# A change to a kernel

A Trainium2 kernel in raw Bass. Each change is traced through the code before it is run; then its result is given, and at the end why.

## The inputs

From the reference program:

~~~python
D_MODEL = 1024
BATCH = 1
SEQ = 256
DEPTH = 1
DEC_BATCH = 8
DEC_SEQ = 8
PAST_LEN = 2048
PAGE_SIZE = 128
D_MIX = D_MODEL
H_A = 4
DK_A = D_MIX // 2 // H_A
DV_A = D_MIX // 2 // H_A
H_B = 4
DV_B = D_MIX // 2 // H_B
DK_B = DV_B // 2
CONV_W = 4
CONV_CH = H_A * (2 * DK_A + DV_A)
CHUNK = 64
N_EXPERTS = 32
TOP_K = 4
D_FF = D_MODEL
SWIGLU_LIMIT = 7.0
SWIGLU_ALPHA = 1.702
MOE_BLOCK = 128
PLE_DIM = 256
EPS = 1e-6
NEG = -1e30
SPLITS = (CONV_CH, H_A * DV_A, H_A, H_A,
          H_B * DK_B, H_B * DK_B, H_B * DV_B, H_B * DV_B, H_B, H_B)
IN_W = sum(SPLITS)
kernel_name = "hymba_gdn_mlstm_moe_ple_step"
~~~

The reference program's inputs, by name, type and shape:

~~~text
x_prompt: float32 [1, 256, 1024]
x_sample: float32 [8, 8, 1024]
p_prompt: float32 [1, 1, 256, 256]
p_sample: float32 [1, 8, 8, 256]
state_conv: float32 [1, 8, 3, 1536]
state_gdn: float32 [1, 8, 4, 128, 128]
state_mlstm_c: float32 [1, 8, 4, 64, 128]
state_mlstm_n: float32 [1, 8, 4, 64]
state_mlstm_m: float32 [1, 8, 4]
norm_attn_g: float32 [1, 1024]
w_in: float32 [1, 1024, 3600]
conv_w: float32 [1, 4, 1536]
gdn_a_log: float32 [1, 4]
gdn_dt_bias: float32 [1, 4]
gdn_norm_g: float32 [1, 128]
mlstm_i_bias: float32 [1, 4]
mlstm_f_bias: float32 [1, 4]
mlstm_norm_g: float32 [1, 512]
w_out: float32 [1, 1024, 1024]
norm_moe_g: float32 [1, 1024]
router_w: float32 [1, 1024, 32]
router_b: float32 [1, 32]
expert_w_gu: float32 [1, 32, 1024, 2048]
expert_b_gu: float32 [1, 32, 2048]
expert_w_down: float32 [1, 32, 1024, 1024]
expert_b_down: float32 [1, 32, 1024]
norm_ple_g: float32 [1, 1024]
ple_gate_w: float32 [1, 1024, 1024]
ple_w: float32 [1, 256, 1024]
final_norm_g: float32 [1024]
~~~

## The kernel

This version passes the check below. Parts that the changes do not touch are left out, as marked.

~~~python
from contextlib import ExitStack
import concourse.bass as bass
# ... lines 3 to 8 stand in the diff
P = 128
D = 1024
KD = D // P
FF = 1024
H = 4
DK = 128
# ... lines 15 to 17 left out
NSEQ = 8
LS = 8
TP = 256
NTOK = TP + NSEQ * LS
ROWS = [128, 128, 64]
OFF = [0, 128, 256]
NE = 32
# ... lines 25 to 28 left out
LIMIT = 7.0
ALPHA = 1.702
SL = 64
NOV = 24
NB = NE + NOV
# ... lines 34 to 40 stand in the diff
C_Z, C_AB, C_QB, C_VB, C_OB, C_IF = 1536, 2048, 2056, 2568, 3080, 3592
def bc(ap, axis, n):
    v = ap.unsqueeze(axis)
    shape = list(v.shape)
    shape[axis] = n
    return v.to_broadcast(shape)
def build(nc, a, o):
    with ExitStack() as ctx:
        sems = {}
        def sb(name, shape, dt=F32):
            return ctx.enter_context(nc.sbuf_tensor(name, shape, dt))
        def sem(name):
# ... lines 53 to 67 stand in the diff
        upto_s = sb("upto_s", [64, 64])
        before = sb("before", [P, P])
# ... lines 70 to 80 left out
        iota_s = sb("iota_s", [P, SL])
        prow = sb("prow", [77, P])
        pcol = sb("pcol", [P, 77])
        bc16 = sb("bc16", [P, 16])
# ... lines 85 to 103 left out
        nst = sb("nst", [P, 4, 3])
# ... lines 105 to 111 stand in the diff
        posb = sb("posb", [P, 3, NB])
# ... lines 113 to 120 stand in the diff
        def take(n):
# ... lines 122 to 134 left out
        wple = ring[:, 0:4 * SLOTW].rearrange("p (k n) -> p k n", k=KD)
        fgain = ring[:, 4 * SLOTW:4 * SLOTW + D]
        srow = ring[:, 10 * SLOTW:11 * SLOTW]
        xs = XS[:, :, :].rearrange("p t d -> p (t d)")
# ... lines 139 to 145 left out
        M_DG, M_P, M_S, M_ST, M_KW = B_P1, B_A, B_T, B_W, B_Y
        M_NUM = scf[:, 8 * 512:8 * 512 + H * 129].rearrange("p (h v) -> p h v", h=H)
        e_at = 0
        def etake(n):
            nonlocal e_at
# ... lines 151 to 166 stand in the diff
        pw = scf[:, 0:3 * D].rearrange("p (t d) -> p t d", t=3)
        gsc = [scf[:, 3 * D + 512 * i:3 * D + 512 * (i + 1)] for i in range(2)]
        szf = szo[:, :, :].rearrange("p c t -> p (c t)")
        plw = szf[:, 0:2048].rearrange("p (k n) -> p k n", k=2)
# ... lines 171 to 174 left out
        p_in = [a["p_prompt"].rearrange("o b t d -> (o b t) d"), a["p_sample"].rearrange("o b t d -> (o b t) d")]
# ... lines 176 to 178 left out
        w_in = a["w_in"].rearrange("o (k p) n -> p (o k) n", p=P)
        w_out = a["w_out"].rearrange("o (k p) n -> p (o k) n", p=P)
        w_gu = a["expert_w_gu"].rearrange("o e (k p) n -> (o e) p k n", p=P)
# ... lines 182 to 194 stand in the diff
        block = ctx.enter_context(nc.Block())
        @block.sync
        def _(sp):
            for t in range(3):
                sp.dma_start(X[0:ROWS[t], t, :], tok_dram(x_in, t)).then_inc(sem("x_in"), 16)
            rows = [("norm_attn_g", 0, 8), ("norm_moe_g", 8, 8), ("norm_ple_g", 16, 8), ("conv_w", 24, 48),
                    ("gdn_norm_g", 72, 1), ("mlstm_norm_g", 73, 4)]
            for name, r, n in rows:
                src = a[name].rearrange("o w (c p) -> (o w c) p", p=P) if name == "conv_w" else \
# ... lines 204 to 215 stand in the diff
                if g >= 2:
                    sp.wait_ge(sem("proj"), sum(x < g - 1 for x, _ in PROD))
                sp.dma_start(wbuf[g % 2], w_in[:, :, c0:c0 + 512]).then_inc(sem(f"group_in{g % 2}"), 16)
                if g == 1:
                    sp.wait_ge(sem("consts1"), 1)
# ... lines 221 to 227 stand in the diff
                            sp.dma_start(Cs[:, s, q, DK:DK + 1], a["state_mlstm_n"][0, s, 2 * q:2 * q + 2, :]
                                         .rearrange("h (k u) -> (h k) u", u=1)).then_inc(sem("C_in"), 16)
                    sp.dma_start(rbias[:, :], a["router_b"].to_broadcast([P, NE])).then_inc(sem("rw_in"), 16)
# ... lines 231 to 253 left out
            for s in range(NSEQ):
                store(o["gdn_s"][0, s].rearrange("h k v -> k h v"), S[:, s, :, :])
                for q in range(2):
                    store(o["c_s"][0, s, 2 * q:2 * q + 2].rearrange("h k v -> (h k) v"), Cs[:, s, q, 0:DK])
# ... lines 258 to 278 stand in the diff
            sp.wait_ge(sem("out"), 16 * nout)
        @block.gpsimd
        def _(pool):
            n = [0]
            def link(ins):
                n[0] += 1
                ins.then_inc(sem("pool_chain"), 1)
                pool.wait_ge(sem("pool_chain"), n[0])
            def keep(ap, pattern, base, cm, fill, op=ALU.is_ge):
                link(nc.gpsimd.affine_select(out=ap, in_=ap, compare_op=op, fill=fill, base=base, pattern=pattern,
                                             channel_multiplier=cm))
            def fill(ap, v):
                link(nc.gpsimd.memset(ap, v))
# ... lines 292 to 340 left out
            for l in range(7):
                s = 1 << l
                nb = P // (2 * s)
                v = lvl[:, l, :].rearrange("p (b x) -> p b x", b=nb)[:, :, s:2 * s]
# ... lines 345 to 350 stand in the diff
            pool.wait_ge(sem("xsT"), 6)
            for i, c in enumerate(order):
# ... lines 353 to 355 left out
                nc.gpsimd.tensor_tensor(XS[:, i % 2, 0:NTOK], qkv[:, c, :], qkv[:, c, :], ALU.mult).then_inc(sem("sq"), 1)
# ... lines 357 to 360 left out
            for t in range(3):
                for i in range(2):
# ... lines 363 to 368 stand in the diff
        @block.tensor
        def _(pe):
            mm = nc.tensor.matmul
            turn = nc.tensor.transpose
            def bank(b, R, h, w):
                return PB[b][0:R, h * P:h * P + w]
# ... lines 375 to 387 stand in the diff
                    R = ROWS[t]
                    pe.wait_ge(sem("xs"), 3 * nth + t + 1)
                    for hb in range(2):
                        i = 2 * t + hb
                        if i >= 2:
                            pe.wait_ge(sem("xT"), 6 * nth + i - 1)
                        for k in range(4):
                            c = 4 * hb + k
                            last = turn(PB[b0 + i % 2][:, k * P:k * P + R], XS[0:R, t, c * P:c * P + P], ident[0:R, 0:R])
# ... lines 397 to 403 stand in the diff
                for k in range(KD):
# ... lines 405 to 407 left out
            for j, (g, c) in enumerate(PROD):
# ... lines 409 to 413 left out
                for k in range(KD):
# ... lines 415 to 417 left out
                    else:
# ... lines 419 to 425 stand in the diff
                    pe.wait_ge(sem("nrm_out"), i - 1)
                mm(PB[1 + i % 2][:, 0:NTOK], ones[:], XS[:, i % 2, 0:NTOK], start=True, stop=True).then_inc(sem("nrm"), 1)
            pe.wait_ge(sem("cnew"), 1)
            pe.wait_ge(sem("proj_out"), len(PROD))
            for c in range(NCH):
# ... lines 431 to 433 left out
                turn(bank(4, 27, c % 4, P), SC[:, 14, 27 * c:27 * c + 27], ident[:]).then_inc(sem("cnewT"), 1)
# ... lines 435 to 441 left out
                .then_inc(sem("cum"), 1)
# ... lines 443 to 447 left out
            for t in range(3):
# ... lines 449 to 470 left out
                pe.wait_ge(sem("A"), t + 1)
# ... lines 472 to 496 left out
                if t == 1:
                    for h in range(H):
                        mm(bank(7, R, h, P), B_WT[:, h, 0:R], Sp[:, h, :], start=True, stop=True)
                    for h in range(H):
# ... lines 501 to 507 stand in the diff
# ... lines 508 to 609 left out
                    pe.wait_ge(sem("x1"), i - 3)
# ... lines 611 to 613 left out
                last.then_inc(sem("x1_ps"), 1)
            turn_x(1, 4)
            pe.wait_ge(sem("xT"), 12)
            pe.wait_ge(sem("x1"), 6)
# ... lines 618 to 623 left out
            last.then_inc(sem("lg_ps"), 1)
# ... lines 625 to 630 left out
# ... lines 631 to 687 stand in the diff
                    last = turn(PB[k][:, OFF[t]:OFF[t] + R], ptk[0:R, t, P * k:P * k + P], ident[0:R, 0:R])
            last.then_inc(sem("pT_ps"), 1)
            pe.wait_ge(sem("pT"), 1)
            for i in range(6):
# ... lines 692 to 698 left out
# ... lines 699 to 705 stand in the diff
# ... lines 706 to 712 left out
        def _(act):
            A = nc.scalar.activation
            n = [0]
            def link(ins):
                n[0] += 1
                ins.then_inc(sem("act_chain"), 1)
                act.wait_ge(sem("act_chain"), n[0])
# ... lines 720 to 728 left out
            A(pcol[:, :], PB[0][:, 0:77], ACT.Copy).then_inc(sem("pcol"), 1)
            act.wait_ge(sem("rows_used"), 1)
            for w in range(CW - 1):
                last = A(xc[:, :, XCW + w::XCS], PB[1][:, 0:24 * NCH].rearrange("p (c s w) -> p c s w", c=NCH, w=CW - 1)[:, :, :, w],
# ... lines 733 to 740 stand in the diff
            A(coef[:, 0:4], bc16[:, 0:4], ACT.Exp).then_inc(sem("expg"), 1)
# ... lines 742 to 801 left out
            act.wait_ge(sem("cum"), 1)
            A(egx[:].rearrange("p s g -> p (s g)"), PB[0][:, 64:128], ACT.Exp).then_inc(sem("expx"), 1)
            for t in range(3):
# ... lines 805 to 808 left out
                A(ms[0:R, t, EINT:EMT + 1, :], ms[0:R, t, EINT:EMT + 1, :], ACT.Exp).then_inc(sem("mexp"), 1)
                A(M_P[0:R, :, 0:R], M_P[0:R, :, 0:R], ACT.Exp).then_inc(sem("pexp"), 1)
                act.wait_ge(sem("warg"), t + 1)
                A(ms[0:R, t, WL:FT + 1, :], ms[0:R, t, WL:FT + 1, :], ACT.Exp).then_inc(sem("wexp"), 1)
            for t in range(3):
                act.wait_ge(sem("x1"), 2 * t + 2)
                if t == 0:
                    act.wait_ge(sem("xs_free"), 1)
# ... lines 817 to 833 stand in the diff
# ... lines 834 to 837 left out
            for i in range(6):
                t, m = i // 2, i % 2
                act.wait_ge(sem("pw_ps"), i + 1)
                A(pw[0:ROWS[t], t, 512 * m:512 * m + 512], PB[2 + i % 2][0:ROWS[t], :], ACT.Copy).then_inc(sem("pw"), 1)
# ... lines 842 to 851 left out
        def _(dve):
            V = nc.vector
            n = [0]
            def link(ins):
                n[0] += 1
                ins.then_inc(sem("dve_chain"), 1)
                dve.wait_ge(sem("dve_chain"), n[0])
            def tell(ins, name, by=1):
                ins.then_inc(sem(name), by)
# ... lines 861 to 866 left out
                    tell(V.tensor_scalar(XS[0:R, t, :], X[0:R, t, :], nst[0:R, 2, t:t + 1], None, ALU.mult), "xs")
            def xT_out(nth, gain, b0):
                for i in range(6):
                    t, hb = i // 2, i % 2
                    R = ROWS[t]
                    dve.wait_ge(sem("xsT"), 6 * nth + i + 1)
                    src = PB[b0 + i % 2][:, :].rearrange("p (k x) -> p k x", k=4)[:, :, 0:R]
# ... lines 874 to 876 left out
# ... lines 877 to 883 stand in the diff
            V.tensor_tensor(igc[:, :, :], g16[:, :, 8:12], bc(bc16[:, 8:12], 1, 3), ALU.add)
# ... lines 885 to 895 left out
            dve.wait_ge(sem("rows_out"), 1)
            L = XC - (CW - 1)
# ... lines 898 to 922 left out
            dve.wait_ge(sem("cum"), 1)
# ... lines 924 to 936 left out
            for t in range(3):
# ... lines 938 to 959 left out
                tell(V.tensor_tensor(B_A[0:R, :, 0:R], ps(5, R), bc(beta[0:R, t, :], 2, R), ALU.mult), "A")
# ... lines 961 to 1015 left out
                tell(V.tensor_tensor(M_DG[0:R, :, 0:R], bc(ident[0:R, 0:R], 1, H), bc(igc[0:R, t, :], 2, R), ALU.mult), "diag")
# ... lines 1017 to 1023 stand in the diff
# ... lines 1024 to 1115 left out
                dve.wait_ge(sem("x1_ps"), i + 1)
                dst = X[0:R, t, 512 * m2:512 * m2 + 512]
                tell(V.tensor_tensor(dst, dst, PB[i % 4][0:R, :], ALU.add), "x1")
            norm(1)
            xT_out(1, 8, 4)
            dve.wait_ge(sem("lg_ps"), 1)
# ... lines 1122 to 1143 left out
            dve.wait_ge(sem("lexp"), 1)
# ... lines 1145 to 1151 stand in the diff
            link(V.scalar_tensor_tensor(posb[0:64, 2, 0:NE], PB[1][0:64, 64:96], 1.0, M_[0:64, 2, :], ALU.add, ALU.mult))
            link(V.memset(posb[64:128, 2, 0:NE], 0.0))
            link(V.tensor_scalar(posb[:, :, 0:NE], posb[:, :, 0:NE], -1.0, None, ALU.add))
            cnt, nov, cum, first = t1[0], t1[1], t1[2], t1[3]
            link(V.tensor_copy(cnt, PB[1][:, 96:96 + NE]))
            link(V.tensor_scalar(nov, cnt, float(SL), None, ALU.is_gt))
            for k in range(2, -(-NTOK // SL)):
# ... lines 1159 to 1165 stand in the diff
            link(V.tensor_reduce(ej, tb[0], AX, ALU.add))
# ... lines 1167 to 1171 left out
            for t in range(3):
                for src, dst in ((posb, posb), (gateb, gateb)):
# ... lines 1174 to 1225 stand in the diff
                t, m2 = i // 2, i % 2
# ... lines 1227 to 1230 left out
                dst = X[0:R, t, 512 * m2:512 * m2 + 512]
                tell(V.tensor_tensor(dst, dst, gsc[i % 2][0:R, :], ALU.add), "x3")
                if m2 == 1:
# ... lines 1234 to 1240 stand in the diff
        "state_mlstm_m", "norm_attn_g", "w_in", "conv_w", "gdn_a_log", "gdn_dt_bias", "gdn_norm_g", "mlstm_i_bias",
# ... lines 1242 to 1258 left out
    for name, shape in _OUTS:
# ... lines 1260 to 1263 left out
~~~

## The check

Each version is built for the chip and then run in the instruction-level simulator with its race detector on. The run must end, and the outputs must be finite and agree with the reference within bounds. A version can fail by a data race, a semaphore race, a deadlock, NaN or inf, wrong values, a read of memory that it has not written, or a refusal by the build. The simulator fills memory that was never written with NaN and refuses most reads of bytes that still belong to an earlier tile.

## Change 1, to the kernel above

~~~diff
--- before.py
+++ after.py
@@ -3,6 +3,7 @@
 from concourse import mybir
 F32 = mybir.dt.float32
 I32 = mybir.dt.int32
+F32R = mybir.dt.float32r
 ALU = mybir.AluOpType
 ACT = mybir.ActivationFunctionType
 AX = mybir.AxisListType.X
@@ -34,7 +35,10 @@
 SLOTW = 2048
 NGU = 8
 NDN = 4
-NSLOT = NGU + NDN
+NCK = NGU + NDN
+NRAW = 6
+NHI = 4
+NSLOT = 12
 XCW = CW - 1 + TP
 XCS = CW - 1 + LS
 XC = XCW + NSEQ * XCS
@@ -53,15 +57,19 @@
             if name not in sems:
                 sems[name] = ctx.enter_context(nc.semaphore(name))
             return sems[name]
-        ring = sb("ring", [P, NSLOT * SLOTW])
+        def twin(name, shape):
+            with nc.sbuf_tensor(name, shape, F32) as plain:
+                pass
+            return plain, sb(name + "_r", shape, F32R)
+        ring, ring_r = twin("ring", [P, NSLOT * SLOTW])
         X = sb("X", [P, 3, D])
-        XS = sb("XS", [P, 3, D])
+        XS, XH_r = twin("XS", [P, 3, D])
         xT = sb("xT", [P, KD, NTOK])
         szo = sb("szo", [P, 8, NTOK])
         qm = sb("qm", [P, H, NTOK])
         kp = sb("kp", [P, 2, NTOK])
         va = sb("va", [P, 3, H, DK + 1])
-        SC = sb("SC", [P, 15, H * P])
+        SC, SC_r = twin("SC", [P, 15, H * P])
         ident = sb("ident", [P, P])
         ones = sb("ones", [P, P])
         upto = sb("upto", [P, P])
@@ -105,7 +113,7 @@
         mhalf = sb("mhalf", [P, 1])
         epsc = sb("epsc", [P, 2])
         bgu = sb("bgu", [P, 16, NE])
-        bdn = sb("bdn", [P, KD, NE])
+        twoI = sb("twoI", [P, SL])
         w16 = sb("w16", [P, KD, 16])
         rw = sb("rw", [P, KD, NE])
         lg = sb("lg", [P, 3, NE])
@@ -113,8 +121,8 @@
         gateb = sb("gateb", [P, 3, NB])
         etabf = sb("etabf", [P, NB])
         etab = sb("etab", [P, NB], I32)
-        ntotf = sb("ntotf", [P, 1])
-        ntot = sb("ntot", [P, 1], I32)
+        ntotf = sb("ntotf", [P, 2])
+        ntot = sb("ntot", [P, 2], I32)
         MPREV, MCUM, MT, MNEW, DEN, RDEN, EINT, EMT, WL, FT = range(10)
         PB = [ctx.enter_context(nc.psum_tensor(f"bank{i}", [P, 512], F32)) for i in range(8)]
         at = 0
@@ -151,16 +159,26 @@
             e_at += n
             assert e_at <= 15 * 512
             return scf[:, e_at - n:e_at]
-        SEL = etake(3 * SL).rearrange("p (t s) -> p t s", t=3)
-        SELG = etake(3 * SL).rearrange("p (t s) -> p t s", t=3)
-        SELT = etake(3 * P)
-        xg = etake(KD * SL).rearrange("p (k s) -> p k s", k=KD)
+        scr = SC_r[:, :, :].rearrange("p b x -> p (b x)")
+        etake(3 * SL)
+        SEL_r = scr[:, e_at - 3 * SL:e_at].rearrange("p (t s) -> p t s", t=3)
+        SELG = etake(3 * P).rearrange("p (t h s) -> p t h s", t=3, h=2)
+        SELT = etake(NTOK)
+        etake(KD * P)
+        xg_r = scr[:, e_at - KD * P:e_at].rearrange("p (k s) -> p k s", k=KD)
+        ag = etake(KD * P).rearrange("p (k h s) -> p k h s", k=KD, h=2)
+        ag_r = scr[:, e_at - KD * P:e_at].rearrange("p (k h s) -> p k h s", k=KD, h=2)
+        hS = etake(2 * FF)
         gt = etake(KD * SL).rearrange("p (k s) -> p k s", k=KD)
         ut = etake(KD * SL).rearrange("p (k s) -> p k s", k=KD)
         sg = etake(KD * SL).rearrange("p (k s) -> p k s", k=KD)
         act_t = etake(KD * SL).rearrange("p (k s) -> p k s", k=KD)
-        ye = etake(KD * SL).rearrange("p (k s) -> p k s", k=KD)
-        yT = etake(D)
+        gT = etake(NTOK)
+        yS = qm[:, :, :].rearrange("p c t -> p (c t)")[:, 0:D]
+        bdr = xT[:, :, :].rearrange("p c t -> p (c t)")[0:NE, 0:D]
+        XH = XS
+        XL, XL_r = (x[:, 10 * SLOTW:10 * SLOTW + 3 * D].rearrange("p (t d) -> p t d", t=3) for x in (ring, ring_r))
+        mgain = ring[:, 10 * SLOTW + 3 * D:10 * SLOTW + 4 * D]
         tb = [scf[:, 1024 * i:1024 * i + NOV * NE].rearrange("p (j e) -> p j e", j=NOV) for i in range(4)]
         t3 = [scf[:, 4096 + 128 * i:4096 + 128 * i + 3 * NE].rearrange("p (t e) -> p t e", t=3) for i in range(10)]
         t1 = [scf[:, 6144 + 64 * i:6144 + 64 * i + NE] for i in range(12)]
@@ -182,13 +200,25 @@
         w_dn = a["expert_w_down"].rearrange("o e (k p) n -> (o e) p k n", p=P)
         def slot(c):
             return ring[:, c * SLOTW:(c + 1) * SLOTW]
+        def raw(c):
+            return slot(NHI + c % NRAW)
+        def raw_r(c):
+            return ring_r[:, (NHI + c % NRAW) * SLOTW:(NHI + c % NRAW + 1) * SLOTW]
+        def hi(c):
+            return slot(c % NHI)
+        def hi_r(c):
+            return ring_r[:, (c % NHI) * SLOTW:(c % NHI + 1) * SLOTW]
         def load_chunk(eng, e, c):
             if c < NGU:
-                src, dst = w_gu[e, :, c, :], slot(c)
+                src, dst = w_gu[e, :, c, :], raw(c)
             else:
                 k = 2 * (c - NGU)
-                src, dst = w_dn[e, :, k:k + 2, :], slot(c).rearrange("p (k n) -> p k n", k=2)
-            eng.dma_start(dst, src).then_inc(sem(f"w_full{c}"), 16)
+                src, dst = w_dn[e, :, k:k + 2, :], raw(c).rearrange("p (k n) -> p k n", k=2)
+            eng.dma_start(dst, src).then_inc(sem(f"w_full{c % NRAW}"), 16)
+        POOL_LO = [2, 5, 8]
+        def lo_count(b, c):
+            mine = POOL_LO if c in POOL_LO else [x for x in range(NCK) if x not in POOL_LO]
+            return sem("lo_pool" if c in POOL_LO else "lo_dve"), len(mine) * b + mine.index(c) + 1
         GROUPS = [("k", 512), ("q", 0), ("v", 1024), ("qkb", C_QB), ("vb", C_VB), ("z", C_Z), ("ob", C_OB)]
         NG = len(GROUPS)
         PROD = [(g, c) for g in range(NG) for c in range(3 if GROUPS[g][0] == "vb" else 4)]
@@ -204,12 +234,11 @@
                     a[name].rearrange("o (c p) -> (o c) p", p=P)
                 sp.dma_start(prow[r:r + n, :], src).then_inc(sem("params_in"), 16)
             for i, name in enumerate(["gdn_a_log", "gdn_dt_bias", "mlstm_i_bias", "mlstm_f_bias"]):
-                sp.dma_start(bc16[:, 4 * i:4 * i + 4], a[name].to_broadcast([P, 4])).then_inc(sem("bc_in"), 16)
-            sp.dma_start(w16[:, :, 0:8], w_in[:, :, C_AB:C_AB + 8]).then_inc(sem("w16_in"), 16)
-            sp.dma_start(w16[:, :, 8:16], w_in[:, :, C_IF:C_IF + 8]).then_inc(sem("w16_in"), 16)
+                sp.dma_start(bc16[:, 4 * i:4 * i + 4], a[name].to_broadcast([P, 4])).then_inc(sem("small_in"), 16)
+            sp.dma_start(w16[:, :, 0:8], w_in[:, :, C_AB:C_AB + 8]).then_inc(sem("small_in"), 16)
+            sp.dma_start(w16[:, :, 8:16], w_in[:, :, C_IF:C_IF + 8]).then_inc(sem("small_in"), 16)
             sp.dma_start(srow[0:24, 0:1536], a["state_conv"].rearrange("o b w c -> (o b w) c")).then_inc(sem("rows_in"), 16)
             sp.dma_start(srow[32:64, 0:2048], a["expert_b_gu"].rearrange("o e n -> (o e) n")).then_inc(sem("rows_in"), 16)
-            sp.dma_start(srow[64:96, 0:1024], a["expert_b_down"].rearrange("o e n -> (o e) n")).then_inc(sem("rows_in"), 16)
             for g, (_, c0) in enumerate(GROUPS):
                 if g == 1:
                     sp.wait_ge(sem("rows_used"), 1)
@@ -221,7 +250,7 @@
                     for s in range(NSEQ):
                         sp.dma_start(S[:, s, :, :], a["state_gdn"][0, s].rearrange("h k v -> k h v")).then_inc(sem("S_in"), 16)
                         sp.dma_start(ms[LS * s:LS * s + LS, 2, MPREV, :], a["state_mlstm_m"][0, s:s + 1, :].to_broadcast([LS, H]))\
-                            .then_inc(sem("m_in"), 16)
+                            .then_inc(sem("S_in"), 16)
                         for q in range(2):
                             sp.dma_start(Cs[:, s, q, 0:DK], a["state_mlstm_c"][0, s, 2 * q:2 * q + 2].rearrange("h k v -> (h k) v"))\
                                 .then_inc(sem("C_in"), 16)
@@ -258,21 +287,28 @@
                     store(o["n_s"][0, s, 2 * q:2 * q + 2].rearrange("h (k u) -> (h k) u", u=1), Cs[:, s, q, DK:DK + 1])
             sp.wait_ge(sem("out"), 16 * nout)
             sp.wait_ge(sem("x1"), 6)
-            for c in range(NSLOT):
+            sp.nop().then_inc(sem("ring_free"), 1)
+            sp.dma_start(mgain, a["norm_moe_g"].to_broadcast([P, D])).then_inc(sem("mgain_in"), 16)
+            for c in range(NRAW):
                 load_chunk(sp, 0, c)
-            sp.dma_start(plw, a["ple_w"].rearrange("o (k p) n -> p (o k) n", p=P)).then_inc(sem("plw_in"), 16)
+            sp.dma_start(plw, a["ple_w"].rearrange("o (k p) n -> p (o k) n", p=P)).then_inc(sem("p_in"), 16)
             for t in range(3):
                 sp.dma_start(ptk[0:ROWS[t], t, :], tok_dram(p_in, t)).then_inc(sem("p_in"), 16)
+            sp.wait_ge(sem("lg_ps"), 1)
+            sp.dma_start(bdr, a["expert_b_down"].rearrange("o e n -> (o e) n")).then_inc(sem("bdr_in"), 16)
+            for c in range(NRAW, NCK):
+                sp.wait_ge(sem("w_used"), c - NRAW + 1)
+                load_chunk(sp, 0, c)
             sp.wait_ge(sem("tables"), 1)
             total = sp.value_load(ntot[0:1, 0:1], min_val=NE, max_val=NB - 1)
             with sp.Fori(1, total) as b:
                 e = sp.value_load(etab[0:1, bass.ds(b, 1)], min_val=0, max_val=NE - 1)
-                for c in range(NSLOT):
-                    sp.wait_ge(sem("w_used"), NSLOT * b - NSLOT + c + 1)
+                for c in range(NCK):
+                    sp.wait_ge(sem("w_used"), NCK * b + (c - NRAW + 1))
                     load_chunk(sp, e, c)
             sp.wait_ge(sem("moe_done"), 1)
-            sp.dma_start(wple, a["ple_gate_w"].rearrange("o (k p) n -> p (o k) n", p=P)).then_inc(sem("wple_in"), 16)
-            sp.dma_start(fgain, a["final_norm_g"].rearrange("(o d) -> o d", o=1).to_broadcast([P, D])).then_inc(sem("fg_in"), 16)
+            sp.dma_start(wple, a["ple_gate_w"].rearrange("o (k p) n -> p (o k) n", p=P)).then_inc(sem("last_in"), 16)
+            sp.dma_start(fgain, a["final_norm_g"].rearrange("(o d) -> o d", o=1).to_broadcast([P, D])).then_inc(sem("last_in"), 16)
             for t in range(3):
                 sp.wait_ge(sem("y_ready"), t + 1)
                 store(y_out[0][OFF[t]:OFF[t] + P, :] if t < 2 else y_out[1], X[0:ROWS[t], t, :])
@@ -345,6 +381,9 @@
                 fill(v, 1.0)
                 keep(v, [[-2 * s, nb], [0, s]], 0, 1, 0.0)
                 keep(v, [[2 * s, nb], [0, s]], s - 1, -1, 0.0)
+            fill(twoI[:], 0.0)
+            for hh in range(2):
+                keep(twoI[:], [[-1, SL]], -SL * hh, 1, 1.0, ALU.not_equal)
             link(nc.gpsimd.iota(iota_i[:], [[1, SL]], base=0, channel_multiplier=0))
             nc.gpsimd.tensor_copy(iota_s[:], iota_i[:]).then_inc(sem("consts2"), 1)
             order = [4, 5, 6, 7, 0, 1, 2, 3]
@@ -363,6 +402,25 @@
                     R = ROWS[t]
                     rsqrt("hms", 2 * t + i + 1, "hrs", ms[0:R, t, 10 + i, :], st[0:R, t, i, :])
             rsqrt("ms", 2, "rs", nst[:, 2, :], nst[:, 1, :])
+            pool.wait_ge(sem("mgain_in"), 16)
+            for t in range(3):
+                R = ROWS[t]
+                pool.wait_ge(sem("xs"), 3 + t + 1)
+                nc.gpsimd.tensor_tensor(XL[0:R, t, :], XS[0:R, t, :], mgain[0:R, :], ALU.mult).then_inc(sem("xgain"), 1)
+            for t in range(3):
+                R = ROWS[t]
+                pool.wait_ge(sem("XH"), t + 1)
+                nc.gpsimd.tensor_tensor(XL_r[0:R, t, :], XL[0:R, t, :], XH[0:R, t, :], ALU.subtract).then_inc(sem("XL"), 1)
+            def low(b, c):
+                pool.wait_ge(sem("hi"), NCK * b + c + 1)
+                nc.gpsimd.tensor_tensor(raw_r(c), raw(c), hi(c), ALU.subtract).then_inc(sem("lo_pool"), 1)
+            pool.wait_ge(sem("tables"), 1)
+            total = pool.value_load(ntot[0:1, 0:1], min_val=NE, max_val=NB - 1)
+            for c in POOL_LO:
+                low(0, c)
+            with pool.Fori(1, total) as b:
+                for c in POOL_LO:
+                    low(b, c)
             rsqrt("ms", 3, "rs", nst[:, 2, :], nst[:, 1, :])
             for t in range(3):
                 rsqrt("ms", 4 + t, "rs", nst[0:ROWS[t], 2, t:t + 1], nst[0:ROWS[t], 1, t:t + 1])
@@ -375,13 +433,11 @@
             pe.wait_ge(sem("consts0"), 1)
             pe.wait_ge(sem("params_in"), 16 * 6)
             turn(PB[0][:, 0:77], prow[:, :], ident[0:77, 0:77]).then_inc(sem("pcolT"), 1)
-            pe.wait_ge(sem("rows_in"), 16 * 3)
+            pe.wait_ge(sem("rows_in"), 16 * 2)
             for c in range(NCH):
                 turn(PB[1][:, 24 * c:24 * c + 24], srow[0:24, c * P:c * P + P], ident[0:24, 0:24])
             for c in range(16):
-                turn(PB[2][:, NE * c:NE * c + NE], srow[32:64, c * P:c * P + P], ident[32:64, 32:64])
-            for c in range(KD):
-                last = turn(PB[3][:, NE * c:NE * c + NE], srow[64:96, c * P:c * P + P], ident[64:96, 64:96])
+                last = turn(PB[2][:, NE * c:NE * c + NE], srow[32:64, c * P:c * P + P], ident[32:64, 32:64])
             last.then_inc(sem("rows_used"), 1)
             def turn_x(nth, b0):
                 for t in range(3):
@@ -397,7 +453,7 @@
                         last.then_inc(sem("xsT"), 1)
             turn_x(0, 4)
             pe.wait_ge(sem("xT"), 6)
-            pe.wait_ge(sem("w16_in"), 32)
+            pe.wait_ge(sem("small_in"), 96)
             pe.wait_ge(sem("pcol"), 1)
             for t in range(3):
                 R = ROWS[t]
@@ -419,7 +475,7 @@
                         last = mm(PB[4 + j % 4][:, 0:NTOK], w[:, k, c * P:c * P + P], xT[:, k, :],
                                   start=(k == 0), stop=(k == KD - 1))
                 last.then_inc(sem("proj"), 1)
-            pe.wait_ge(sem("rows_out"), 3)
+            pe.wait_ge(sem("rows_out"), 2)
             for i in range(8):
                 pe.wait_ge(sem("sq"), i + 1)
                 if i >= 2:
@@ -501,7 +557,7 @@
                         last = mm(bank(6, R, h, P), qkv[:, h, tk], Sp[:, h, :], start=True, stop=True)
                     last.then_inc(sem("wqS_ps"), 1)
                 if t == 2:
-                    pe.wait_ge(sem("S_in"), 16 * NSEQ)
+                    pe.wait_ge(sem("S_in"), 32 * NSEQ)
                     for h in range(H):
                         for s in range(NSEQ):
                             c = 64 * h + LS * s
@@ -631,57 +687,95 @@
             for u in range(3):
                 last = mm(PB[1][:, 96:96 + NE], ones[0:ROWS[u], :], t3[0][0:ROWS[u], u, :], start=(u == 0), stop=(u == 2))
             last.then_inc(sem("pos_ps"), 1)
+            pe.wait_ge(sem("gates"), 1)
+            for t in range(3):
+                last = turn(PB[2][0:NE, OFF[t]:OFF[t] + ROWS[t]], gateb[0:ROWS[t], t, 0:NE], ident[0:ROWS[t], 0:ROWS[t]])
+            last.then_inc(sem("gT_ps"), 1)
+            pe.wait_ge(sem("gT"), 1)
+            pe.wait_ge(sem("bdr_in"), 16)
+            for i in range(6):
+                t, n = i // 2, i % 2
+                if i >= 2:
+                    pe.wait_ge(sem("x1"), 6 + i - 1)
+                mm(PB[4 + n][0:ROWS[t], :], gT[0:NE, OFF[t]:OFF[t] + ROWS[t]], bdr[:, 512 * n:512 * n + 512],
+                   start=True, stop=True).then_inc(sem("x1_ps"), 1)
             def gather(b):
                 pe.wait_ge(sem("sel"), b + 1)
                 for k in range(KD):
-                    for t in range(3):
-                        R = ROWS[t]
-                        last = mm(PB[0][:, SL * k:SL * k + SL], XS[0:R, t, P * k:P * k + P], SEL[0:R, t, :],
-                                  start=(k == 0 and t == 0), stop=(t == 2), skip_group_check=True)
-                last.then_inc(sem("xg_ps"), 1)
+                    for part, src in enumerate((XH_r, XL_r)):
+                        for t in range(3):
+                            R = ROWS[t]
+                            at0 = P * (k % 4) + SL * part
+                            last = mm(PB[6 + k // 4][:, at0:at0 + SL], src[0:R, t, P * k:P * k + P], SEL_r[0:R, t, :],
+                                      start=(k % 4 == 0 and part == 0 and t == 0), stop=(t == 2), skip_group_check=True)
+                    if k % 4 == 3:
+                        last.then_inc(sem("xg_ps"), 1)
+            def turn_select(b):
+                pe.wait_ge(sem("yS"), 2 * b + 2)
+                pe.wait_ge(sem("selg"), b + 1)
+                for t in range(3):
+                    R = ROWS[t]
+                    last = mm(PB[4][:, OFF[t]:OFF[t] + R], SELG[0:R, t, :, :].rearrange("p h s -> p (h s)"), ident[0:R, 0:R],
+                              start=True, stop=True)
+                last.then_inc(sem("selT_ps"), 1)
+            def scatter(b, gathers):
+                pe.wait_ge(sem("selT"), b + 1)
+                for i in range(6):
+                    t, n = i // 2, i % 2
+                    if i == 4:
+                        pe.wait_ge(sem("xg"), 2 * gathers)
+                    mm(PB[[4, 5, 2, 3, 6, 7][i]][0:ROWS[t], :], SELT[:, OFF[t]:OFF[t] + ROWS[t]], yS[:, 512 * n:512 * n + 512],
+                       start=True, stop=True).then_inc(sem("x2_ps"), 1)
+            def chunk(b, c, last_c, lhs, out):
+                s_, v = lo_count(b, c)
+                pe.wait_ge(sem("hi"), NCK * b + c + 1)
+                rows_ = 1 if c < NGU else 2
+                width = SLOTW // rows_
+                for kk in range(rows_):
+                    for part, w in enumerate((hi_r(c), raw_r(c))):
+                        if part == 1 and kk == 0:
+                            pe.wait_ge(s_, v)
+                        for n in range(width // 512):
+                            first = (c in (0, NGU)) and kk == 0 and part == 0
+                            last = mm(PB[out + n][:, :], lhs(rows_ * (c if c < NGU else c - NGU) + kk),
+                                      w[:, width * kk + 512 * n:width * kk + 512 * n + 512],
+                                      start=first, stop=(c == last_c and kk == rows_ - 1 and part == 1), skip_group_check=True)
+                last.then_inc(sem("w_used"), 1)
+            def expert(b, first):
+                pe.wait_ge(sem("xg"), 2 * b + 2)
+                for c in range(NGU):
+                    chunk(b, c, NGU - 1, lambda k: xg_r[:, k, :], 0)
+                gather(b + 1)
+                if not first:
+                    turn_select(b - 1)
+                pe.wait_ge(sem("hS"), 2 * b + 2)
+                for m in range(2 * KD):
+                    last = mm(PB[m // 8][:, SL * (m % 8):SL * (m % 8) + SL], hS[:, P * m:P * m + P], twoI[:, :],
+                              start=(m % 8 == 0), stop=True, skip_group_check=True)
+                    if m % 8 == 7:
+                        last.then_inc(sem("hT_ps"), 1)
+                if not first:
+                    scatter(b - 1, b + 2)
+                    pe.wait_ge(sem("x2"), 6 * b - 4)
+                pe.wait_ge(sem("act"), b + 1)
+                for c in range(NGU, NCK):
+                    chunk(b, c, NCK - 1, lambda k: ag_r[:, k, :, :].rearrange("p h s -> p (h s)"), 4)
+                if not first:
+                    pe.wait_ge(sem("x2"), 6 * b)
+            pe.wait_ge(sem("XL"), 3)
+            pe.wait_ge(sem("x1"), 12)
             pe.wait_ge(sem("tables"), 1)
             total = pe.value_load(ntot[0:1, 0:1], min_val=NE, max_val=NB - 1)
             gather(0)
-            with pe.Fori(0, total) as b:
-                pe.wait_ge(sem("xg"), b + 1)
-                for k in range(KD):
-                    pe.wait_ge(sem(f"w_full{k}"), 16 * b + 16)
-                    for m in range(16):
-                        last = mm(PB[1 + m // 8][:, SL * (m % 8):SL * (m % 8) + SL], slot(k)[:, P * m:P * m + P], xg[:, k, :],
-                                  start=(k == 0 and m % 8 == 0), stop=(k == KD - 1), skip_group_check=True)
-                    last.then_inc(sem("w_used"), 1)
-                gather(b + 1)
-                pe.wait_ge(sem("selg"), b + 1)
-                for t in range(3):
-                    out, src, one = PB[6][0:SL, OFF[t]:OFF[t] + ROWS[t]], SELG[0:ROWS[t], t, :], ident[0:ROWS[t], 0:ROWS[t]]
-                    last = mm(out, src, one, start=True, stop=True) if t == 0 else turn(out, src, one)
-                last.then_inc(sem("selT_ps"), 1)
-                pe.wait_ge(sem("act"), b + 1)
-                for c in range(NDN):
-                    pe.wait_ge(sem(f"w_full{NGU + c}"), 16 * b + 16)
-                    for kk in range(2):
-                        k = 2 * c + kk
-                        for m in range(KD):
-                            last = mm(PB[3][:, SL * m:SL * m + SL], slot(NGU + c)[:, D * kk + P * m:D * kk + P * m + P], act_t[:, k, :],
-                                      start=(k == 0 and m == 0), stop=(k == KD - 1), skip_group_check=True)
-                    last.then_inc(sem("w_used"), 1)
-                pe.wait_ge(sem("ye"), b + 1)
-                for m in range(KD):
-                    out = PB[4 + m // 4][0:SL, P * (m % 4):P * (m % 4) + P]
-                    last = mm(out, ye[:, m, :], ident[:], start=True, stop=True) if m == 0 else turn(out, ye[:, m, :], ident[:])
-                last.then_inc(sem("yT_ps"), 1)
-                pe.wait_ge(sem("yT"), b + 1)
-                for i in range(6):
-                    t, n = i // 2, i % 2
-                    R = ROWS[t]
-                    if i >= 2:
-                        pe.wait_ge(sem("x2"), 6 * b + i - 1)
-                    mm(PB[6 + n][:, :], SELT[0:SL, OFF[t]:OFF[t] + P], yT[0:SL, 512 * n:512 * n + 512],
-                       start=True, stop=True).then_inc(sem("x2_ps"), 1)
-                pe.wait_ge(sem("x2"), 6 * b + 6)
+            expert(0, True)
+            with pe.Fori(1, total) as b:
+                expert(b, False)
+            last_b = pe.value_load(ntot[0:1, 1:2], min_val=NE - 1, max_val=NB - 2)
+            turn_select(last_b)
+            scatter(last_b, last_b + 2)
+            pe.wait_ge(sem("x2"), 6 * total)
             nc.tensor.nop().then_inc(sem("moe_done"), 1)
-            pe.wait_ge(sem("p_in"), 48)
-            pe.wait_ge(sem("plw_in"), 16)
+            pe.wait_ge(sem("p_in"), 64)
             for t in range(3):
                 R = ROWS[t]
                 for k in range(2):
@@ -699,7 +793,7 @@
                 last.then_inc(sem("pw_ps"), 1)
             turn_x(2, 4)
             pe.wait_ge(sem("xT"), 18)
-            pe.wait_ge(sem("wple_in"), 16)
+            pe.wait_ge(sem("last_in"), 32)
             for i in range(6):
                 t, n = i // 2, i % 2
                 R = ROWS[t]
@@ -733,8 +827,7 @@
                          ACT.Copy)
             last.then_inc(sem("rows_out"), 1)
             A(bgu[:].rearrange("p c e -> p (c e)"), PB[2][:, :], ACT.Copy).then_inc(sem("rows_out"), 1)
-            A(bdn[:].rearrange("p c e -> p (c e)"), PB[3][:, 0:KD * NE], ACT.Copy).then_inc(sem("rows_out"), 1)
-            act.wait_ge(sem("bc_in"), 64)
+            act.wait_ge(sem("small_in"), 96)
             act.wait_ge(sem("zabs"), 1)
             link(A(z8[:].rearrange("p t g -> p (t g)"), t8[:].rearrange("p t g -> p (t g)"), ACT.Exp, scale=-1.0))
             A(beta[:], g16[:, :, 4:8], ACT.Exp, scale=-1.0).then_inc(sem("expg"), 1)
@@ -817,17 +910,56 @@
                 squares(t, XS[:, t, :]).then_inc(sem("ss"), 1)
             act.wait_ge(sem("larg"), 1)
             A(t3[1][:, :, :], t3[1][:, :, :], ACT.Exp).then_inc(sem("lexp"), 1)
+            for t in range(3):
+                act.wait_ge(sem("xgain"), t + 1)
+                act.wait_ge(sem("xsT"), 6 + 2 * t + 2)
+                A(XH_r[0:ROWS[t], t, :], XL[0:ROWS[t], t, :], ACT.Copy).then_inc(sem("XH"), 1)
+            act.wait_ge(sem("gT_ps"), 1)
+            A(gT[0:NE, :], PB[2][0:NE, 0:NTOK], ACT.Copy).then_inc(sem("gT"), 1)
+            def gathered(b):
+                act.wait_ge(sem("xg_ps"), 2 * b + 1)
+                A(xg_r[:, 0:4, :].rearrange("p k s -> p (k s)"), PB[6][:, :], ACT.Copy).then_inc(sem("xg"), 1)
+            def high(b, c):
+                act.wait_ge(sem(f"w_full{c % NRAW}"), 32 * b + 16 * (c // NRAW) + 16)
+                if not (type(b) is int and b == 0 and c < NHI):
+                    act.wait_ge(sem("w_used"), NCK * b + (c - NHI + 1))
+                A(hi_r(c), raw(c), ACT.Copy).then_inc(sem("hi"), 1)
+            def take_y(b):
+                act.wait_ge(sem("w_used"), NCK * b + NCK)
+                for n in range(2):
+                    A(yS[:, 512 * n:512 * n + 512], PB[4 + n][:, :], ACT.Copy).then_inc(sem("yS"), 1)
+            def take_select(b):
+                act.wait_ge(sem("selT_ps"), b + 1)
+                A(SELT, PB[4][:, 0:NTOK], ACT.Copy).then_inc(sem("selT"), 1)
+            def expert(b, first):
+                for c in range(NHI):
+                    high(b, c)
+                if not first:
+                    take_y(b - 1)
+                for c in range(NHI, NGU):
+                    high(b, c)
+                act.wait_ge(sem("w_used"), NCK * b + NGU)
+                A(hS[:, 0:512], PB[0][:, :], ACT.Copy)
+                A(hS[:, 512:1024], PB[1][:, :], ACT.Copy).then_inc(sem("hS"), 1)
+                high(b, 8)
+                if not first:
+                    take_select(b - 1)
+                gathered(b + 1)
+                high(b, 9)
+                act.wait_ge(sem("gt"), b + 1)
+                A(sg, gt, ACT.Sigmoid, scale=ALPHA).then_inc(sem("sig"), 1)
+                high(b, 10)
+                high(b, 11)
+            act.wait_ge(sem("ring_free"), 1)
             act.wait_ge(sem("tables"), 1)
             total = act.value_load(ntot[0:1, 0:1], min_val=NE, max_val=NB - 1)
-            with act.Fori(0, total) as b:
-                act.wait_ge(sem("selT_ps"), b + 1)
-                A(SELT[0:SL, 0:NTOK], PB[6][0:SL, 0:NTOK], ACT.Copy).then_inc(sem("selT"), 1)
-                act.wait_ge(sem("gt"), b + 1)
-                A(sg, gt, ACT.Sigmoid, scale=ALPHA).then_inc(sem("sig"), 1)
-                act.wait_ge(sem("yT_ps"), b + 1)
-                A(yT[0:SL, 0:512], PB[4][0:SL, :], ACT.Copy)
-                link_last = A(yT[0:SL, 512:1024], PB[5][0:SL, :], ACT.Copy)
-                link_last.then_inc(sem("yT"), 1)
+            gathered(0)
+            expert(0, True)
+            with act.Fori(1, total) as b:
+                expert(b, False)
+            last_b = act.value_load(ntot[0:1, 1:2], min_val=NE - 1, max_val=NB - 2)
+            take_y(last_b)
+            take_select(last_b)
             act.wait_ge(sem("moe_done"), 1)
             for t in range(3):
                 squares(t, XS[:, t, :]).then_inc(sem("ss"), 1)
@@ -877,7 +1009,7 @@
             dve.wait_ge(sem("pcol"), 1)
             xT_out(0, 0, 4)
             dve.wait_ge(sem("g16_ps"), 1)
-            dve.wait_ge(sem("bc_in"), 64)
+            dve.wait_ge(sem("small_in"), 96)
             V.tensor_copy(g16[:, 0:2, :].rearrange("p t g -> p (t g)"), PB[0][:, 0:32])
             link(V.tensor_copy(g16[0:64, 2, :], PB[0][0:64, 32:48]))
             V.tensor_tensor(gl8[:, :, 0:4], g16[:, :, 0:4], bc(bc16[:, 4:8], 1, 3), ALU.add)
@@ -1017,7 +1149,7 @@
                 if t == 1:
                     V.tensor_copy(m(MPREV), ms[:, 0, MNEW, :])
                 if t == 2:
-                    dve.wait_ge(sem("m_in"), 16 * NSEQ)
+                    dve.wait_ge(sem("S_in"), 32 * NSEQ)
                 dve.wait_ge(sem("C_ps"), t + 1)
                 Cps = PB[4][0:R, 0:4 * R].rearrange("p (h x) -> p h x", h=H)
                 link(V.tensor_tensor(M_P[0:R, :, 0:R], Cps, bc(nL, 1, H), ALU.add))
@@ -1145,7 +1277,8 @@
             link(V.tensor_tensor(E_, E_, M_, ALU.mult))
             link(V.tensor_reduce(c5, E_, AX, ALU.add))
             link(V.reciprocal(c5, c5))
-            link(V.tensor_tensor(gateb[:, :, 0:NE], E_, bc(c5, 2, NE), ALU.mult))
+            tell(V.tensor_tensor(gateb[:, :, 0:NE], E_, bc(c5, 2, NE), ALU.mult), "gates")
+            dve.wait_ge(sem("gates"), 1)
             dve.wait_ge(sem("pos_ps"), 1)
             link(V.scalar_tensor_tensor(posb[:, 0:2, 0:NE], PB[1][:, 0:64].rearrange("p (t e) -> p t e", t=2), 1.0, M_[:, 0:2, :],
                                         ALU.add, ALU.mult))
@@ -1159,7 +1292,8 @@
                 link(V.scalar_tensor_tensor(nov, cnt, float(SL * k), nov, ALU.is_gt, ALU.add))
             link(V.tensor_tensor_scan(cum, ones[:, 0:NE], nov, 0.0, ALU.mult, ALU.add))
             link(V.tensor_tensor(first, cum, nov, ALU.subtract))
-            link(V.tensor_scalar(ntotf[:], cum[:, NE - 1:NE], float(NE), None, ALU.add))
+            V.tensor_scalar(ntotf[:, 0:1], cum[:, NE - 1:NE], float(NE), None, ALU.add)
+            link(V.tensor_scalar(ntotf[:, 1:2], cum[:, NE - 1:NE], float(NE - 1), None, ALU.add))
             V.tensor_copy(ntot[:], ntotf[:])
             ej, fj, sj = scf[:, 7480:7480 + NOV], scf[:, 7510:7510 + NOV], scf[:, 7540:7540 + NOV]
             link(V.tensor_tensor(tb[0], bc(iota_s[:, 0:NOV], 2, NE), bc(cum, 1, NOV), ALU.is_ge))
@@ -1174,52 +1308,94 @@
                     link(V.tensor_tensor(tb[1], tb[0], bc(src[:, t, 0:NE], 1, NOV), ALU.mult))
                     link(V.tensor_reduce(dst[:, t, NE:NB], tb[1], AX, ALU.add))
                 link(V.tensor_tensor(posb[:, t, NE:NB], posb[:, t, NE:NB], sj, ALU.subtract))
-            V.memset(SELT[:, NTOK:3 * P], 0.0)
             V.tensor_copy(etabf[:, 0:NE], iota_s[:, 0:NE])
             link(V.tensor_scalar(etabf[:, NE:NB], ej, float(NE - 1), None, ALU.min))
             tell(V.tensor_copy(etab[:], etabf[:]), "tables")
             dve.wait_ge(sem("tables"), 1)
+            for i in range(6):
+                t, m2 = i // 2, i % 2
+                R = ROWS[t]
+                dve.wait_ge(sem("x1_ps"), 6 + i + 1)
+                dst = X[0:R, t, 512 * m2:512 * m2 + 512]
+                V.tensor_tensor(dst, dst, PB[4 + m2][0:R, :], ALU.add).then_inc(sem("x1"), 1)
+            dve.wait_ge(sem("x1"), 12)
             def select(b):
                 for t in range(3):
-                    ins = V.tensor_scalar(SEL[:, t, :], iota_s[:], posb[:, t, bass.ds(b, 1)], None, ALU.is_equal)
+                    ins = V.tensor_scalar(SEL_r[:, t, :], iota_s[:], posb[:, t, bass.ds(b, 1)], None, ALU.is_equal)
                 tell(ins, "sel")
+            def select_gated(b):
+                for t in range(3):
+                    ins = V.tensor_scalar(SELG[:, t, :, :], bc(iota_s[:], 1, 2), posb[:, t, bass.ds(b, 1)], gateb[:, t, bass.ds(b, 1)],
+                                          ALU.is_equal, ALU.mult)
+                tell(ins, "selg")
             def gathered(b):
-                dve.wait_ge(sem("xg_ps"), b + 1)
-                tell(V.tensor_tensor(xg, PB[0][:, :].rearrange("p (k s) -> p k s", k=KD), bc(pcol[:, 8:16], 2, SL), ALU.mult), "xg")
+                dve.wait_ge(sem("xg_ps"), 2 * b + 2)
+                V.tensor_copy(xg_r[:, 4:8, :].rearrange("p k s -> p (k s)"), PB[7][:, :]).then_inc(sem("xg"), 1)
+            def low(b, c):
+                if c not in POOL_LO:
+                    dve.wait_ge(sem("hi"), NCK * b + c + 1)
+                    V.tensor_tensor(raw_r(c), raw(c), hi(c), ALU.subtract).then_inc(sem("lo_dve"), 1)
+            def add_y(b, i):
+                t, m2 = i // 2, i % 2
+                R = ROWS[t]
+                dve.wait_ge(sem("x2_ps"), 6 * b + i + 1)
+                dst = X[0:R, t, 512 * m2:512 * m2 + 512]
+                V.tensor_tensor(dst, dst, PB[[4, 5, 2, 3, 6, 7][i]][0:R, :], ALU.add).then_inc(sem("x2"), 1)
+            def expert(b, first):
+                e = dve.value_load(etab[0:1, bass.ds(b, 1)], min_val=0, max_val=NE - 1)
+                low(b, 0)
+                low(b, 1)
+                select(b + 1)
+                if not first:
+                    select_gated(b - 1)
+                for c in range(2, NGU):
+                    low(b, c)
+                dve.wait_ge(sem("w_used"), NCK * b + NGU)
+                V.tensor_copy(hS[:, 1024:1536], PB[2][:, :])
+                V.tensor_copy(hS[:, 1536:2048], PB[3][:, :]).then_inc(sem("hS"), 1)
+                low(b, 8)
+                gathered(b + 1)
+                low(b, 9)
+                bias = lambda c0: bgu[:, c0:c0 + 8, bass.ds(e, 1)].to_broadcast([P, 8, SL])
+                dve.wait_ge(sem("hT_ps"), 2 * b + 1)
+                V.tensor_tensor(gt, PB[0][:, :].rearrange("p (k s) -> p k s", k=KD), bias(0), ALU.add).then_inc(sem("lp"), 1)
+                dve.wait_ge(sem("lp"), 6 * b + 1)
+                V.tensor_scalar(gt, gt, LIMIT, None, ALU.min).then_inc(sem("gt"), 1)
+                dve.wait_ge(sem("hT_ps"), 2 * b + 2)
+                V.tensor_tensor(ut, PB[1][:, :].rearrange("p (k s) -> p k s", k=KD), bias(8), ALU.add).then_inc(sem("lp"), 1)
+                dve.wait_ge(sem("lp"), 6 * b + 2)
+                V.tensor_scalar(ut, ut, LIMIT, -LIMIT, ALU.min, ALU.max).then_inc(sem("lp"), 1)
+                dve.wait_ge(sem("lp"), 6 * b + 3)
+                dve.wait_ge(sem("gt"), b + 1)
+                V.scalar_tensor_tensor(ut, ut, 1.0, gt, ALU.add, ALU.mult).then_inc(sem("lp"), 1)
+                dve.wait_ge(sem("lp"), 6 * b + 4)
+                dve.wait_ge(sem("sig"), b + 1)
+                V.tensor_tensor(act_t, ut, sg, ALU.mult).then_inc(sem("lp"), 1)
+                dve.wait_ge(sem("lp"), 6 * b + 5)
+                V.tensor_copy(ag_r[:, :, 0, :], act_t).then_inc(sem("lp"), 1)
+                dve.wait_ge(sem("lp"), 6 * b + 6)
+                V.tensor_tensor(ag_r[:, :, 1, :], act_t, ag[:, :, 0, :], ALU.subtract).then_inc(sem("act"), 1)
+                if not first:
+                    add_y(b - 1, 0)
+                    add_y(b - 1, 1)
+                low(b, 10)
+                if not first:
+                    add_y(b - 1, 2)
+                    add_y(b - 1, 3)
+                low(b, 11)
+                if not first:
+                    add_y(b - 1, 4)
+                    add_y(b - 1, 5)
             total = dve.value_load(ntot[0:1, 0:1], min_val=NE, max_val=NB - 1)
             select(0)
             gathered(0)
-            with dve.Fori(0, total) as b:
-                e = dve.value_load(etab[0:1, bass.ds(b, 1)], min_val=0, max_val=NE - 1)
-                select(b + 1)
-                for t in range(3):
-                    ins = V.tensor_scalar(SELG[:, t, :], iota_s[:], posb[:, t, bass.ds(b, 1)], gateb[:, t, bass.ds(b, 1)],
-                                          ALU.is_equal, ALU.mult)
-                tell(ins, "selg")
-                dve.wait_ge(sem("w_used"), NSLOT * b + NGU)
-                bias = lambda c0: bgu[:, c0:c0 + 8, bass.ds(e, 1)].to_broadcast([P, 8, SL])
-                V.tensor_tensor(gt, PB[1][:, :].rearrange("p (k s) -> p k s", k=KD), bias(0), ALU.add).then_inc(sem("lp"), 1)
-                dve.wait_ge(sem("lp"), 4 * b + 1)
-                V.tensor_scalar(gt, gt, LIMIT, None, ALU.min).then_inc(sem("gt"), 1)
-                V.tensor_tensor(ut, PB[2][:, :].rearrange("p (k s) -> p k s", k=KD), bias(8), ALU.add).then_inc(sem("lp"), 1)
-                dve.wait_ge(sem("lp"), 4 * b + 2)
-                V.tensor_scalar(ut, ut, LIMIT, -LIMIT, ALU.min, ALU.max).then_inc(sem("lp"), 1)
-                dve.wait_ge(sem("lp"), 4 * b + 3)
-                dve.wait_ge(sem("gt"), b + 1)
-                V.scalar_tensor_tensor(ut, ut, 1.0, gt, ALU.add, ALU.mult).then_inc(sem("lp"), 1)
-                dve.wait_ge(sem("lp"), 4 * b + 4)
-                dve.wait_ge(sem("sig"), b + 1)
-                V.tensor_tensor(act_t, ut, sg, ALU.mult).then_inc(sem("act"), 1)
-                gathered(b + 1)
-                dve.wait_ge(sem("w_used"), NSLOT * b + NSLOT)
-                V.tensor_tensor(ye, PB[3][:, :].rearrange("p (k s) -> p k s", k=KD),
-                                bdn[:, :, bass.ds(e, 1)].to_broadcast([P, KD, SL]), ALU.add).then_inc(sem("ye"), 1)
-                for i in range(6):
-                    t, m2 = i // 2, i % 2
-                    R = ROWS[t]
-                    dve.wait_ge(sem("x2_ps"), 6 * b + i + 1)
-                    dst = X[0:R, t, 512 * m2:512 * m2 + 512]
-                    V.tensor_tensor(dst, dst, PB[6 + m2][0:R, :], ALU.add).then_inc(sem("x2"), 1)
+            expert(0, True)
+            with dve.Fori(1, total) as b:
+                expert(b, False)
+            last_b = dve.value_load(ntot[0:1, 1:2], min_val=NE - 1, max_val=NB - 2)
+            select_gated(last_b)
+            for i in range(6):
+                add_y(last_b, i)
             norm(2)
             xT_out(2, 16, 4)
             for i in range(6):
@@ -1234,7 +1410,7 @@
                     dve.wait_ge(sem("ss"), 9 + t + 1)
                     tell(V.tensor_scalar(nst[0:R, 1, t:t + 1], nst[0:R, 0, t:t + 1], 1.0 / D, EPS, ALU.mult, ALU.add), "ms")
                     dve.wait_ge(sem("rs"), 3 + t + 1)
-                    dve.wait_ge(sem("fg_in"), 16)
+                    dve.wait_ge(sem("last_in"), 32)
                     tell(V.scalar_tensor_tensor(X[0:R, t, :], X[0:R, t, :], nst[0:R, 2, t:t + 1], fgain[0:R, :],
                                                 ALU.mult, ALU.mult), "y_ready")
 _INS = ["x_prompt", "x_sample", "p_prompt", "p_sample", "state_conv", "state_gdn", "state_mlstm_c", "state_mlstm_n",
~~~

### Trace

1. Hunks in order.
   - F32R is added. NSLOT stays 12, split by NHI=4 and NRAW=6.
   - `twin` makes F32 and F32R names for ring, XS and SC. `bdn` leaves, `twoI` enters, `ntot` and `ntotf` widen to 2.
   - The SC carve-up is new; yS sits in qm, bdr in xT, XL and mgain in ring slots 10-11.
   - raw, hi and lo_count helpers appear; `w_full` shrinks to six.
   - `bc_in`+`w16_in` become `small_in`, `m_in` joins `S_in`, `plw_in` joins `p_in`, `wple_in`+`fg_in` become `last_in`.
   - SP gets ring_free, the mgain and bdr loads, and a six-deep chunk queue.
   - Pool makes twoI, XL and three low parts per expert.
   - PE gets the bias matmuls, split gather, token-major expert, hT and a scatter delayed by one trip.
   - ACT and DVE get the matching XH, hi, hS, yS, SELT, low and add work.

2. Space and aliases. `with nc.sbuf_tensor(...) as plain: pass` frees the bytes, then `sb(name + "_r", ...)` takes the same shape and width at once, so both names cover one range. bdn's 1024 bytes per partition leave and twoI's 256 enter, so SBUF shrinks.
   SC carve in words: SEL 0-192, SELG to 576, SELT to 896, xg to 1920, ag to 2944, hS to 4992, gt 5504, ut 6016, sg 6528, act_t 7040, gT 7360, below 7680.

3. gT is written while routing scratch is live. Does it overlap? tb ends by 4096, t3 by 5344, t1 by 6912, and ej starts at 7480. gT at 7040-7360 misses all. The other carves are written after `tables`.

4. Merged semaphores. small_in receives 4+2 DMAs = 96, and all three waiters ask 96. S_in receives 8+8 = 256 = 32*8, asked in full by PE and DVE. p_in gets 64 and last_in 32, both asked in full. rows_in is 32 and rows_out 2. No printed wait accepts a partial sum of a merged group. An S_in wait in left-out lines cannot be ruled out.

5. XH and XL. Pool waits mgain_in and `xs` 3+t+1, writes XL. ACT waits xgain t+1 and xsT 6+2t+2, so both readers of XS finished before XH_r overwrites it. Pool waits XH t+1 and writes XL_r in place. PE waits `XL` 3 before gather(0). At t=2 only 64 rows are written, and gather reads `[0:R]`.

6. Bias path. PE transposes gateb after `gates` into PB2; ACT copies to gT; bdr loads after lg_ps, the last printed xT reader. The matmuls use PB4/5: i=2 waits x1>=7, the first add; i=5 waits 10, whose fourth add drained PB5. DVE waits x1_ps 7..12. DVE gets there after `tables`, whose inputs precede this on PE, so no cycle.
   The sum of gate times bias over experts equals the old per-expert bias under the gate.

7. Chunk loads. Chunk c takes raw slot c%6 (ring 4-9). SP at trip b waits w_used 12b+c-5, the count after the slot's previous chunk. b=1, c=0: 7, which is chunk 6 of expert 0. w_full0 reaches 32b+16 for c=0 and 32b+32 for c=6; c=6 is issued only after chunk 0 was used, so two in-flight DMAs never share it. This respects the Trainium skill's DMA warning about shared completion semaphores.

8. hi and lo. hi slot c%4 is rewritten by ACT after w_used 12b+c-3: c=4, b=0 asks 1, chunk 0. Low parts: Pool 2,5,8 gives 3b+1..3; DVE order 0,1,3,4,6,7,9,10,11 matches `mine.index(c)`. PE waits hi, then lo before raw_r. Each waits on its predecessor, so SP's reload follows ACT's read and the lo write.

9. F32R operands. XH_r, XL_r, SEL_r, xg_r, hi_r, raw_r, ag_r are all written through the F32R name by an engine before PE reads them, and both operands of each such matmul are F32R. Pool touches no PSUM.

10. Accumulation. Gather: start only at k%4==0, part 0, t 0, in banks 6 and 7; later columns find clear bits and overwrite, as the PSUM page of the Trainium skill describes, and M is 128 so all quadrants are cleared. Chunks: start at c=0 or 8, first kk, part 0, for each bank n. hT: start at m%8==0. The selT pieces each start and finish, with nothing open across them.

11. Algebra. In each k of xg, columns 0-63 are high, 64-127 low.

12. Middle trip b=5, PE. xg>=12; chunks 0-7 to banks 0-3; gather(6) waits sel 7, which DVE gives after low(5,1). turn_select(4) waits yS 10, so PB4 is drained, and selg 5. hS>=12 comes from ACT (banks 0,1) and DVE (2,3). hT goes to banks 0,1. scatter(4) waits selT 5, writes 4,5,2,3; i=4 waits xg>=14, both copies of banks 6,7. x2>=26 frees 4,5; act>=6; chunks 8-11 write 4,5; x2>=30 ends the trip.
    Could chunk 0 of b=6 hit bank 0 or 1 under a DVE read? `act` follows both hT reads, and PE waited on it.

13. Is there a cycle? ACT: hi 0-3, take_y(4) at w_used 60, hi 4-7, hS, hi 8, take_select(4), gathered(6), hi 9, sigmoid on gt, hi 10, 11. DVE: low 9 needs hi 9, before gt, and ACT reaches it without gt. add_y 0,1 come before low 10, so PE's x2>=26 does not need chunk 10. add_y 4,5 follow low 11, whose hi needs only w_used 68. No cycle.

14. Reuse of scratch. xg_r is rewritten after the new gather, later than chunks 0-7. ag_r is rewritten after w_used 12b+8. SELG is rewritten after hi 12b+1, whose ACT wait 12b-3 lies after turn_select(b-2). yS is rewritten at w_used 12b, after scatter(b-2). lp counts six per trip, 6b+1..6b+6, matching the waits.

15. Ends. First: expert(0, True) skips the delayed work and the hi slots wait on ring_free. Last: total<=55, posb index 55 < NB=56. last_b=total-1; scatter asks xg 2*(total+1), and total+1 gathers ran. x2 reaches 6*total before moe_done. wple and fgain load afterwards.

16. yS in qm and bdr in xT: the home of ptk is in left-out lines. plw takes 2048 of szf's 2560 words, so the 768-word ptk is not wholly there. An overlap with qm would corrupt it, but no printed line shows one.

17. Forecast. No printed line yields a fault. The riskiest new access is the scatter into banks 6 and 7 beside the gather copies, closed by `pe.wait_ge(sem("xg"), 2 * gathers)`. Residual risk lies in ptk's place, an unseen S_in wait and builder rules on F32R. A pass is expected.

Verdict before the run: it passes the check (chance of passing: 77 in 100).

### Result

The version read memory that it had not written, or went out of bounds.

~~~text
RuntimeError: Attempt to read data for sbuf tensor XS (id: 9) accessed memory that's potentially conflicting with
  - XS_r (line 55, 
~~~

## Trying a fix

Step 2 rightly gives both names of a `twin` one range, and step 5 orders the accesses, but neither asks which name last wrote a byte. The message, cut after "line 55", refuses a read through `XS` (id 9) that conflicts with `XS_r`; line 55 is the allocation in `sb`, not the read. ACT writes `XH_r[0:ROWS[t], t, :]`, signals `XH`, and Pool then subtracts `XH[0:R, t, :]`, where `XH = XS` is the plain name. That is likely the refused read, the first printed one after an F32R write. The change set it off with that alias. The same slip stands in `hi(c)`, read by both `low` functions after ACT wrote `hi_r(c)`, and in `ag[:, :, 0, :]` after DVE wrote `ag_r`. The repair must read each rounded high part through the name that wrote it; writing it plainly instead would leave the F32R matmuls reading the wrong name.

~~~diff
--- before.py
+++ after.py
@@ -177,5 +177,5 @@
         yS = qm[:, :, :].rearrange("p c t -> p (c t)")[:, 0:D]
         bdr = xT[:, :, :].rearrange("p c t -> p (c t)")[0:NE, 0:D]
-        XH = XS
+        XH = XH_r
         XL, XL_r = (x[:, 10 * SLOTW:10 * SLOTW + 3 * D].rearrange("p (t d) -> p t d", t=3) for x in (ring, ring_r))
         mgain = ring[:, 10 * SLOTW + 3 * D:10 * SLOTW + 4 * D]
@@ -206,5 +206,5 @@
             return ring_r[:, (NHI + c % NRAW) * SLOTW:(NHI + c % NRAW + 1) * SLOTW]
         def hi(c):
-            return slot(c % NHI)
+            return hi_r(c)
         def hi_r(c):
             return ring_r[:, (c % NHI) * SLOTW:(c % NHI + 1) * SLOTW]
@@ -1375,5 +1375,5 @@
                 V.tensor_copy(ag_r[:, :, 0, :], act_t).then_inc(sem("lp"), 1)
                 dve.wait_ge(sem("lp"), 6 * b + 6)
-                V.tensor_tensor(ag_r[:, :, 1, :], act_t, ag[:, :, 0, :], ALU.subtract).then_inc(sem("act"), 1)
+                V.tensor_tensor(ag_r[:, :, 1, :], act_t, ag_r[:, :, 0, :], ALU.subtract).then_inc(sem("act"), 1)
                 if not first:
                     add_y(b - 1, 0)
~~~

All three high parts are now read through the name that wrote them. Raw chunks are written by DMA under `ring` and read as `raw(c)` before `raw_r(c)` replaces them, so their names already agree. No count, address or space total changes. New risk: a subtract now mixes one F32 and one F32R input, which the build could refuse. A fault in the expert loop, which the stopped run may not have reached, or a plain reuse of `XS`, `SC` or `ring` could also show. A pass is more likely than not. Chance of passing: 72 in 100.

The patched version passed the check.

The run confirms that no read is refused any more and that F32 and F32R inputs may meet in one subtract; the patched version was not run on a chip. The patch only quiets the check: addresses, widths, waits and the order of instructions stay as they were, one input of each of these subtracts is now typed F32R instead of F32, and the split into high and low parts is kept. The hunks for `hi(c)` and `ag` were not tested alone, so the need for each is not proven. The names `XH` and `hi(c)` remain and now stand for F32R ranges.

## Why change 1 failed

The checker refuses most reads under one name of bytes last written under the other. The rule comes from the check's description and the message. The message does not print the line of the read, but the hunk `XH = XH_r` is the only one in the patch that changes a read of `XS`, and with it the refusal is gone, so the read was Pool's subtract. Sharing alone is allowed, since the patched version keeps `twin`. Before the change XS had one name. The code already orders write before read by semaphore, and address and width are equal, so from the code only the checker objects; no chip run is shown.

The trace in hindsight. Step 2 saw the overlap, "both names cover one range", and drew only a space conclusion. Step 5 traced "Pool waits XH t+1 and writes XL_r in place" for order alone and passed over the operand's name. Step 9 asked the right question only for PE: "written through the F32R name by an engine before PE reads them". The same table for Pool and DVE would have shown the three mixed pairs. The check's text, which refuses bytes "that still belong to an earlier tile", hinted at the rule beforehand. Step 8 counted the semaphores of the low parts correctly but did not look at the name in `hi(c)`.

Step 3 stands: t1 ends at 6144 + 704 + 32 = 6880, inside its bound of 6912. Step 17's "No printed line yields a fault" is false, since the Pool subtract is printed. It sought the risk in banks 6 and 7, and the patched version passed with those lines unchanged. Its doubts about ptk's place and an unseen S_in wait did not show in that run either.

To carry over. When a change puts two tensor names on the same SBUF bytes, list for every read, on every engine, the name of the last write to those bytes; under this checker most reads through the other name fail even where semaphores order them.
